# A change to a kernel

A Trainium2 kernel in raw Bass. Each change is traced through the code before it is run; then its result is given, and at the end why.

## The inputs

From the reference program:

~~~python
D_MODEL = 1024
BATCH = 1
SEQ = 256
DEPTH = 2
DEC_BATCH = 8
DEC_SEQ = 4
PAST_LEN = 2048
PAGE_SIZE = 128
MIX_WIDTH = D_MODEL
CONV_WIDTH = MIX_WIDTH // 2
CONV_K = 3
DN_HEADS = 4
DN_HEAD_DIM = (MIX_WIDTH - CONV_WIDTH) // DN_HEADS
DN_WIDTH = DN_HEADS * DN_HEAD_DIM
DN_CONV_K = 4
DN_CHUNK = 64
D_FF = 2816
N_EXPERTS = 8
TOP_K = 2
D_EXPERT = D_FF // 2
N_DENSE = (DEPTH + 1) // 2
N_MOE = DEPTH // 2
DEEPNORM_ALPHA = (2.0 * DEPTH) ** 0.25
DEEPNORM_BETA = (8.0 * DEPTH) ** -0.25
LN_EPS = 1e-5
RMS_EPS = 1e-6
OFF_CB = 0
OFF_CC = OFF_CB + CONV_WIDTH
OFF_CH = OFF_CC + CONV_WIDTH
OFF_QKV = OFF_CH + CONV_WIDTH
OFF_Z = OFF_QKV + 3 * DN_WIDTH
OFF_BETA = OFF_Z + DN_WIDTH
OFF_A = OFF_BETA + DN_HEADS
P_TOTAL = OFF_A + DN_HEADS
kernel_name = 'hymba_conv_gdn_deepnorm_adaln_step'
F32 = jnp.float32
_drawn_inputs = setup_inputs
def setup_inputs(seed: int = 0) -> dict:
    key = jax.random.key(seed)
    ks = jax.random.split(key, 32)
    nrm = jax.random.normal
    d = D_MODEL
    dt = jnp.exp(jax.random.uniform(ks[10], (DEPTH, DN_HEADS), F32, np.log(1e-3), np.log(1e-1)))
    return {
        'x_prompt': nrm(ks[0], (BATCH, SEQ, d), F32),
        'x_sample': nrm(ks[1], (DEC_BATCH, DEC_SEQ, d), F32),
        'state_conv': nrm(ks[2], (DEPTH, DEC_BATCH, CONV_K - 1, CONV_WIDTH), F32),
        'state_dn_conv': nrm(ks[3], (DEPTH, DEC_BATCH, DN_CONV_K - 1, 3 * DN_WIDTH), F32),
        'state_dn': 0.1 * nrm(ks[4], (DEPTH, DEC_BATCH, DN_HEADS, DN_HEAD_DIM, DN_HEAD_DIM), F32),
        'c_prompt': nrm(ks[5], (BATCH, d), F32),
        'c_sample': nrm(ks[6], (DEC_BATCH, d), F32),
        'w_in': nrm(ks[7], (DEPTH, d, P_TOTAL), F32) * d ** -0.5,
        'conv_w': nrm(ks[8], (DEPTH, CONV_K, CONV_WIDTH), F32) * CONV_K ** -0.5,
        'dn_conv_w': nrm(ks[9], (DEPTH, DN_CONV_K, 3 * DN_WIDTH), F32) * DN_CONV_K ** -0.5,
        'a_log': jnp.log(jax.random.uniform(ks[11], (DEPTH, DN_HEADS), F32, 1.0, 16.0)),
        'dt_bias': dt + jnp.log(-jnp.expm1(-dt)),
        'dn_norm_w': 1.0 + 0.02 * nrm(ks[12], (DEPTH, DN_HEAD_DIM), F32),
        'w_out': nrm(ks[13], (DEPTH, MIX_WIDTH, d), F32) * MIX_WIDTH ** -0.5 * DEEPNORM_BETA,
        'w_ada': nrm(ks[14], (DEPTH, d, 6 * d), F32) * d ** -0.5 * 0.2,
        'b_ada': 0.02 * nrm(ks[15], (DEPTH, 6 * d), F32),
        'ln_g': 1.0 + 0.02 * nrm(ks[16], (DEPTH, 2, d), F32),
        'ln_b': 0.02 * nrm(ks[17], (DEPTH, 2, d), F32),
        'w_ff_gate': nrm(ks[18], (N_DENSE, d, D_FF), F32) * d ** -0.5,
        'w_ff_up': nrm(ks[19], (N_DENSE, d, D_FF), F32) * d ** -0.5,
        'w_ff_down': nrm(ks[20], (N_DENSE, D_FF, d), F32) * D_FF ** -0.5 * DEEPNORM_BETA,
        'w_router': nrm(ks[21], (N_MOE, d, N_EXPERTS), F32) * d ** -0.5,
        'b_router': 0.01 * nrm(ks[22], (N_MOE, N_EXPERTS), F32),
        'w_exp_gate': nrm(ks[23], (N_MOE, N_EXPERTS, d, D_EXPERT), F32) * d ** -0.5,
        'w_exp_up': nrm(ks[24], (N_MOE, N_EXPERTS, d, D_EXPERT), F32) * d ** -0.5,
        'w_exp_down': nrm(ks[25], (N_MOE, N_EXPERTS, D_EXPERT, d), F32) * D_EXPERT ** -0.5 * DEEPNORM_BETA,
    }
def setup_inputs(seed=0):
    import zlib
    import numpy as np
    out = dict(_drawn_inputs(seed))
    spreads = {}
    factors = {'dn_norm_w': 7.359, 'b_router': 4.078}
    for name, (base, spread) in spreads.items():
        noise = np.random.default_rng([zlib.crc32(name.encode()), seed]).standard_normal(out[name].shape)
        drawn = base * np.exp(spread * noise) if base else spread * noise
        out[name] = jnp.asarray(drawn.astype(out[name].dtype))
    for name, factor in factors.items():
        out[name] = (out[name] * factor).astype(out[name].dtype)
    return out
~~~

## The kernel

This version passes the check below. Parts that the changes do not touch are left out, as marked.

~~~python
from contextlib import ExitStack
import concourse.bass as bass
from concourse import mybir
F32 = mybir.dt.float32
F32R = mybir.dt.float32r
ALU = mybir.AluOpType
ACT = mybir.ActivationFunctionType
AX_X = mybir.AxisListType.X
P = 128
D = 1024
KT = D // P
NP_ = 256
# ... lines 13 to 15 left out
N = NP_ + NS
# ... lines 17 to 29 left out
NE = 8
DX = FF // 2
XT = DX // P
# ... lines 33 to 48 left out
GRP = {'A': (2, 3, [0, 1, 2, 3]), 'B': (6, 7, [4, 5, 6, 7])}
XCB = -(-DX // 256)
XUP = 2 * XCB
XD_K = [6, XT - 6]
XDB = D // 256
XB = XUP + 2 * XDB
XRAW = 8
XSPLIT = 4
TT = 96
NTT = N // TT
DENSE = 2
CAPS = [min(N, 2 * N // (r + 1)) for r in range(NE)]
CAPS = [c + c % 2 for c in CAPS]
# ... lines 62 to 74 stand in the diff
        SPREAD.append(P // _rest)
    else:
        SLOTS.append((_r, SLOT_OFF[_r], CAPS[_r]))
# ... lines 78 to 90 stand in the diff
        if r < DENSE:
            for b in range(XB):
                if b < XUP:
# ... lines 94 to 99 stand in the diff
                    out.append((r, b, 4, CHUNK[b // 4] * P))
# ... lines 101 to 103 left out
def columns(i, w_):
    step = 512 // SPREAD[i]
    return [(a, min(a + step, w_)) for a in range(0, w_, step)]
def boxes(i, w_):
    cs = columns(i, w_)
    wide = cs[0][1] - cs[0][0]
    last = cs[-1][1] - cs[-1][0]
    n_ = SLOTS[i][2]
    if last == wide:
        return [(n_ * len(cs), 0, wide)]
    return [(n_ * len(cs), 0, last), (n_ * (len(cs) - 1), last, wide)]
# ... lines 115 to 117 left out
def halves_of(n_):
    return sum(len(TILES[DENSE + x // 2]) for x in range(n_))
# ... lines 120 to 126 stand in the diff
FIRST3 = (7, 0)
def paired(l, c):
# ... lines 129 to 134 left out
    last = []
    def more_ada(n=1):
        for _ in range(n):
# ... lines 138 to 301 left out
Y_BANKS = {(0, 0): 3, (1, 0): 7, (2, 0): 5, (0, 1): 2, (1, 1): 0, (2, 1): 1}
Y_AT = {8: (0, 0), 9: (1, 0), 11: (2, 0), 12: (0, 1), 15: (1, 1), 16: (2, 1)}
Y_ROWS = [min(P, N - c * P) for c in range(3)]
# ... lines 305 to 366 left out
        elif s[0] in ('pt', 'wo') and s[3] == 0:
# ... lines 368 to 371 left out
DOWN_BANKS = ((0, 1), (7, 2))
UP_CB = FF // 256
UP_ROUNDS = UP_CB // 3
DOWN_K = [8, 8, 6]
# ... lines 376 to 416 left out
HOMES = [home_of(*x) for x in THREE]
# ... lines 418 to 442 left out
def rep(ap, at, n):
    a = ap.unsqueeze(at)
    shape = list(a.shape)
    shape[at] = n
    return a.broadcast_to(shape)
def program(nc, ins, outs, steps=None):
    steps = STEPS if steps is None else steps
    with ExitStack() as ctx:
        def sb(name, shape, dt=F32):
            return ctx.enter_context(nc.sbuf_tensor(name, shape, dt))
        sems = {}
        def S(name):
            if name not in sems:
                sems[name] = ctx.enter_context(nc.semaphore(name))
            return sems[name]
        bank = [ctx.enter_context(nc.psum_tensor(f"bank{i}", [P, 512], F32)) for i in range(8)]
# ... lines 459 to 475 left out
        ident = sb("ident", [P, P])
# ... lines 477 to 480 left out
        mask_at = (nc.sbuf_base + 63) // 64 * 64
# ... lines 482 to 503 left out
        limit = nc.sbuf_usable_end
        def at(name, off, shape, dt=F32):
# ... lines 506 to 572 left out
        X = nc.alloc_sbuf_tensor_at("X", [P, NU, P], F32, offset=hi_at)
# ... lines 574 to 593 left out
        WTM = at("WTM", TT_O + KT * N + 2 * N, [P, 2, NS])
# ... lines 595 to 603 left out
        def at_m(name, off, shape, dt=F32):
            n = 1
            for x in shape[1:]:
                n *= x
            assert mask_at + 4 * (off + n) <= limit, (name, mask_at + 4 * (off + n) - limit)
            return nc.alloc_sbuf_tensor_at(name, shape, dt, offset=mask_at + 4 * off)
# ... lines 610 to 623 left out
        YSH = at_m("YSH", 2048, [P, 2, D], F32R)
        YSL = at_m("YSL", 4096, [P, 2, D], F32R)
# ... lines 626 to 628 left out
        hi_x = list(hi)
        for i in (2, 3):
            hi_x.append(at_m(f"hi{i}", o, [P, BLK], F32R)); o += BLK
        ST = at_m("ST", o, [P, len(SLOTS), N], F32R); o += len(SLOTS) * N
        UG = at_m("UG", o, [P, KT, NSLOT])
        GLB = at_m("GLB", o, [P, 2, D])
        ZO = at_m("ZO", o + 2 * D, [P, 3, D]); o += KT * NSLOT
        OH = at_m("OH", o, [TT, NTT, NSLOT], F32R)
# ... lines 637 to 643 left out
        HRX = nc.alloc_sbuf_tensor_at("HRX", [P, XT, WMAX], F32, offset=uh_at)
# ... lines 645 to 647 left out
        IOTA = at_m("IOTA", o, [TT, WMAX]); o += WMAX
        IDX = at_m("IDX", o, [P, NE]); o += NE
        PR = at_m("PR", o, [TT, NTT, NE]); o += NTT * NE
        EQ = at_m("EQ", o, [TT, NTT, NE]); o += NTT * NE
        SELP = at_m("SELP", o, [TT, 2 * NTT + 1, NE]); o += (2 * NTT + 1) * NE
        SEL = SELP[:, NTT:2 * NTT, :]
# ... lines 654 to 671 stand in the diff
        def turned(r, ci):
# ... lines 673 to 675 left out
            for f in range(0, CHUNK[ci], 2):
                n_f = min(2, CHUNK[ci] - f)
                out.append((slice(4 * ci + f, 4 * ci + f + n_f), slice(0, w_),
# ... lines 679 to 684 stand in the diff
            dve.tensor_tensor(lo_x[g % XRAW][:, 0:XG[g][2] * XG[g][3]], x_raw(g),
                              hi_x[g % XSPLIT][:, 0:XG[g][2] * XG[g][3]].bitcast(F32),
                              ALU.subtract).then_inc(S("x_lo_made"), 1)
        def walk(fn):
            fills = [0] * 8
            for i, s in enumerate(steps):
# ... lines 691 to 700 left out
        def _(sp):
# ... lines 702 to 714 left out
            def step(s, i, base):
# ... lines 716 to 760 left out
                elif k == 'ffn':
# ... lines 762 to 779 left out
                    for r in range(0, 2):
                        for b in range(6):
# ... lines 782 to 784 left out
                            sp.wait_ge(S(name), r * 6 + (v - 6))
                            src = wd[k0 * P:(k0 + kk) * P, bass.ds((r * 2 + b // 3) * 256, 256)]
                            sp.dma_start(dst(n + b, kk), src.rearrange("(k p) n -> p k n", p=P)).then_inc(
                                S(f"raw_full{(n + b) % RAW}"), 16)
                    for b in range(12):
# ... lines 790 to 800 stand in the diff
                        elif g < XRAW:
                            sp.wait_ge(S("x_added"), 4)
                        else:
                            sp.wait_ge(S("x_mm"), g - XRAW + 1)
# ... lines 805 to 824 left out
            def then(ins_):
                count[0] += 1
                ins_.then_inc(S("pool_step"), 1)
                pool.wait_ge(S("pool_step"), count[0])
# ... lines 829 to 895 left out
        def _(pe):
# ... lines 897 to 903 left out
            def tiles(base, b, t, m, kt, xh, xl, start=True, stop=True, nth=1, last=True):
                s_ = half_of(m)
                wh = hi[s_][:, 0:kt * 256].rearrange("p (k n) -> p k n", k=kt)
# ... lines 907 to 909 left out
                             xh[:, k, :], xl[:, k, :], start and k == 0, stop and k == kt - 1)
                return mm
            def x_tiles(b, t, g, xh, xl, start=True, stop=True):
                _, _, kk, w_ = XG[g]
                wh = hi_x[g % XSPLIT][:, 0:kk * w_].rearrange("p (k n) -> p k n", k=kk)
                wl = lo_x[g % XRAW][:, 0:kk * w_].rearrange("p (k n) -> p k n", k=kk)
                for k in range(kk):
                    mm = mm3(bank[b][:, 0:N], wh[:, k, t * P:t * P + P], wl[:, k, t * P:t * P + P],
                             xh[:, k, :], xl[:, k, :], start and k == 0, stop and k == kk - 1)
                return mm
            def slot_tiles(out, g, xh, xl, start, stop):
                _, _, kk, w_ = XG[g]
                wh = hi_x[g % XSPLIT][:, 0:kk * w_].rearrange("p (k n) -> p k n", k=kk)
                wl = lo_x[g % XRAW][:, 0:kk * w_].rearrange("p (k n) -> p k n", k=kk)
                for k in range(kk):
                    pe.matmul(out, xh[:, k, :], wh[:, k, :], start=start and k == 0, stop=False)
                    pe.matmul(out, xh[:, k, :], wl[:, k, :], start=False, stop=False)
                    mm = pe.matmul(out, xl[:, k, :], wh[:, k, :], start=False, stop=stop and k == kk - 1)
                return mm
            def rest_block(g):
                r, b, kk, w_ = XG[g]
# ... lines 931 to 933 left out
                pe.wait_ge(S(f"x_full{g % XRAW}"), 16 * (g // XRAW + 1))
# ... lines 935 to 948 left out
                else:
# ... lines 950 to 953 left out
                    if first and h == 0:
                        pe.wait_ge(S("y_scaled"), DENSE * XDB)
# ... lines 956 to 959 left out
                for k in range(kk):
                    for q, (c0, c1) in enumerate(columns(i, w_)):
# ... lines 962 to 967 stand in the diff
            def sum_part(x, src, first=False, last=False):
# ... lines 969 to 1012 left out
            def step(s, i, base):
# ... lines 1014 to 1410 left out
                elif k == 'moe':
# ... lines 1412 to 1426 left out
                    for q in range(QTR):
# ... lines 1428 to 1431 left out
                        for d in (2 * q, 2 * q + 1):
# ... lines 1433 to 1439 stand in the diff
                            pe.wait_ge(read[7], base[7] + 1)
# ... lines 1441 to 1444 left out
# ... lines 1445 to 1460 stand in the diff
                    turn_u(3)
                    for v, u in enumerate(UG_ORDER):
                        d, c0, c1 = u // 2, UG_CUT[u % 2], UG_CUT[u % 2 + 1]
                        if v == 0:
# ... lines 1465 to 1468 left out
# ... lines 1469 to 1475 stand in the diff
# ... lines 1476 to 1488 left out
                    def slot_masks(i):
# ... lines 1490 to 1504 left out
                        if i == len(SLOTS) - 1:
                            for c in range(NTT):
                                mm = pe.matmul(bank[6 + i % 2][0:1 + NSEQ, N + 8:N + 8 + w_], seqs[0:TT, c // 2, :],
                                               OH[:, c, off:off + w_].bitcast(F32), start=(c == 0), stop=(c == NTT - 1))
# ... lines 1509 to 1514 stand in the diff
                            pe.wait_ge(S("dg_made"), 1)
                            for c in range(NTT):
                                mm = pe.matmul(bank[1][:, c * TT:c * TT + TT], ones[0:TT, :],
                                               DG[:, r, c, :], start=True, stop=True)
                            mm.then_inc(S("gb_summed"), 1)
                        rest_due(g)
                        pe.wait_ge(S("x_lo_made"), g + 1)
                        if g == 1:
                            pe.wait_ge(S("ug_read_act"), KT)
                            pe.wait_ge(S("ug_read_dve"), KT)
                        if b < XUP:
# ... lines 1526 to 1529 left out
                        else:
                            cb = (b - XUP) // 2
                            k0 = XD_K[0] * (b % 2)
                            if b < XUP + 2:
# ... lines 1534 to 1539 stand in the diff
                                mm = x_tiles(4 + 2 * (cb % 2) + t, t, g, XHH[:, k0:k0 + kk, :], XHL[:, k0:k0 + kk, :],
                                             b % 2 == 0, b % 2 == 1)
                        mm.then_inc(S("x_mm"), 1)
# ... lines 1543 to 1562 left out
                    def turn_rest(r, ci):
# ... lines 1564 to 1573 left out
                        for j, fs in enumerate(rest_tiles(i, ci)):
                            w_ = SLOTS[i][2] * len(fs)
                            mm = pe.transpose(bank[(0 if ci == 2 else 4) + j][:, 2 * P:2 * P + w_],
# ... lines 1577 to 1597 stand in the diff
                        pe.wait_ge(read[3], base[3] + j)
# ... lines 1599 to 1620 left out
                    for g in range(XFIRST[DENSE], NX):
                        r, b, kk, w_ = XG[g]
                        rs = r - DENSE
                        rest_due(g)
                        pe.wait_ge(S("x_lo_made"), g + 1)
                        if b == 0:
                            pe.wait_ge(S("ugl_made"), rs + 1)
                        if g == XFIRST[DENSE]:
# ... lines 1629 to 1631 left out
                            pe.wait_ge(S("y_scaled"), DENSE * XDB)
# ... lines 1633 to 1678 left out
        def _(act):
# ... lines 1680 to 1685 left out
            def hi_part(m):
                n, cols = SPLITS[m]
# ... lines 1688 to 1693 stand in the diff
                    act.wait_ge(S("x_mm"), g - XSPLIT + 1)
                act.activation(hi_x[q][:, 0:XG[g][2] * XG[g][3]], x_raw(g), ACT.Copy).then_inc(S("x_hi_made"), 1)
            def past_in(l):
                act.dma_start(SIN[0:24, 0:QT * P], ins['state_dn_conv'][l].rearrange("s k c -> (s k) c")).then_inc(S("past_loaded"), 16)
                act.dma_start(SIN[0:16, QT * P:], ins['state_conv'][l].rearrange("s k c -> (s k) c")).then_inc(S("past_loaded"), 16)
            def scale_x(ab):
                for d in range(KT):
                    op = act.activation(xT[:, d, :], xT[:, d, :], ACT.Identity, bias=ab[:, 1, d:d + 1],
                                        scale=ab[:, 0, d:d + 1])
# ... lines 1703 to 1713 left out
            def step(s, i, base):
# ... lines 1715 to 1954 left out
                elif k == 'ffn':
# ... lines 1956 to 1977 left out
                    for b in range(2 * UP_CB, FFN_BLOCKS):
# ... lines 1979 to 1984 left out
                        if x in (3, 6, 9):
                            q = x // 3 - 1
# ... lines 1987 to 1993 stand in the diff
                        v = slice(x // NTT * 512, x // NTT * 512 + 512)
# ... lines 1995 to 2001 stand in the diff
# ... lines 2002 to 2005 left out
                    for u in range(0, 2 * KT, 2):
                        v = UG_ORDER.index(u)
                        act.wait_ge(S("ug_full"), v + 1)
# ... lines 2009 to 2017 stand in the diff
                            act.wait_ge(S("gb_summed"), r + 1)
                            act.copy(GB[:, :], bank[1][:, 0:N]).then_inc(S("gb_made"), 1)
                        if b < XUP and b % 2 == 0:
                            act.wait_ge(S("x_mm"), g + 1)
# ... lines 2022 to 2024 left out
                        elif b < XUP:
                            act.wait_ge(S("xhf_made"), r * XCB + (j + 1))
                            act.activation(XHH[:, 2 * j:2 * j + n_t, :], XHF[:, 0:n_t, :], ACT.Copy).then_inc(S("xhh_made"), 1)
# ... lines 2028 to 2104 left out
                    for c in range(3):
# ... lines 2106 to 2109 left out
                        act.activation(RS[0:n_, c:c + 1], RS[0:n_, c:c + 1], ACT.Exp, scale=-0.5).then_inc(S("ln_rstd"), 1)
# ... lines 2111 to 2113 left out
                        store(dst, ZO[0:Y_ROWS[c], c, :], "y_stored")
# ... lines 2115 to 2120 stand in the diff
            count_u = [0]
            def then(ins_):
                count[0] += 1
                ins_.then_inc(S("dve_step"), 1)
                dve.wait_ge(S("dve_step"), count[0])
# ... lines 2126 to 2181 left out
            def step(s, i, base):
# ... lines 2183 to 2600 left out
                elif k == 'ffn':
# ... lines 2602 to 2628 left out
                    for cb in range(4):
# ... lines 2630 to 2640 left out
                        for t in range(2):
# ... lines 2642 to 2644 left out
                            if (cb, t) == (3, 0):
                                last.then_inc(S("x_added"), 1)
                        last.then_inc(S(f"down_read{cb % 2}"), 1)
                    dve.wait_ge(S("down_read1"), 3)
                    dve.nop().then_inc(S("x_added"), 1)
                elif k == 'moe':
# ... lines 2651 to 2657 stand in the diff
                    def first_of(src, top, dst):
                        then(dve.tensor_tensor(EQ[:, :, :], src, rep(top, 2, NE), ALU.is_equal))
                        then(dve.tensor_tensor(EQ[:, :, :], EQ[:, :, :], rep(IDX[0:TT, :], 1, NTT), ALU.mult))
# ... lines 2661 to 2672 stand in the diff
                        dve.tensor_tensor(UTL[:, x % NTT, v], bank[x][0:TT, :], UTH[:, x % NTT, v].bitcast(F32),
# ... lines 2674 to 2680 stand in the diff
                    then(dve.tensor_reduce(NLE[:, :], RNX[:, :, :], AX_X, ALU.add))
# ... lines 2682 to 2687 left out
                    def onehot(r):
                        dve.tensor_tensor(OH[:, :, SLOT_OFF[r]:SLOT_OFF[r] + CAPS[r]], rep(IOTA[:, 0:CAPS[r]], 1, NTT),
                                          rep(POSR[:, :, r], 2, CAPS[r]), ALU.is_equal).then_inc(S("onehot_made"), 1)
# ... lines 2691 to 2693 left out
                    onehot(DENSE + 1)
# ... lines 2695 to 2707 stand in the diff
                        then(dve.tensor_reduce(top, PR[:, :, :], AX_X, ALU.add))
# ... lines 2709 to 2715 stand in the diff
                        op.then_inc(S("dg_made"), 1)
                    dve.wait_ge(S("x_scaled"), 2 * l + 2)
                    dve.wait_ge(S("u_split"), QTR * (l + 1))
                    for u in range(1, 2 * KT, 2):
                        v = UG_ORDER.index(u)
                        dve.wait_ge(S("ug_full"), v + 1)
# ... lines 2722 to 2736 stand in the diff
                            dve.wait_ge(S("x_mm"), g + 1)
# ... lines 2738 to 2744 left out
                            dve.nop().then_inc(S("xhf_made"), 1)
# ... lines 2746 to 2872 left out
~~~

## The check

Each version is built for the chip and then run in the instruction-level simulator with its race detector on. The run must end, and the outputs must be finite and agree with the reference within bounds. A version can fail by a data race, a semaphore race, a deadlock, NaN or inf, wrong values, a read of memory that it has not written, or a refusal by the build. The simulator fills memory that was never written with NaN and refuses most reads of bytes that still belong to an earlier tile.

## Change 1, to the kernel above

~~~diff
--- before.py
+++ after.py
@@ -62,13 +62,24 @@
 SLOTS = []
 SLOT_OFF = {}
 SPREAD = []
+WMAX = max(CAPS[DENSE:])
+SHARED = NE
+TAIL = P // 4
+SHARED_FROM = {DENSE: P + TAIL, DENSE + 1: P}
+assert 2 * N - 3 * (SHARED_FROM[DENSE] + 1) <= SHARED_FROM[DENSE + 1]
+for _r in SHARED_FROM:
+    assert CAPS[_r] - SHARED_FROM[_r] <= TAIL
+    CAPS[_r] = SHARED_FROM[_r]
 for _r in range(DENSE, NE):
+    if _r == NE - 1:
+        SLOT_OFF[SHARED] = sum(w_ for _, _, w_ in SLOTS)
+        SHARED_SLOT = len(SLOTS)
+        SLOTS.append((SHARED, SLOT_OFF[SHARED], TAIL))
+        SPREAD.append(P // TAIL)
     SLOT_OFF[_r] = sum(w_ for _, _, w_ in SLOTS)
     _rest = CAPS[_r] - P
-    assert _rest <= P // 2
+    assert _rest <= TAIL
     if _rest > 0:
-        _rest = P // 4 if _rest <= P // 4 else P // 2
-        CAPS[_r] = P + _rest
         SLOTS.append((_r, SLOT_OFF[_r] + _rest, P))
         SPREAD.append(1)
         SLOTS.append((_r, SLOT_OFF[_r], _rest))
@@ -78,13 +89,20 @@
         SPREAD.append(1)
 NSLOT = sum(w_ for _, _, w_ in SLOTS)
 TILES = {r: [i for i, t in enumerate(SLOTS) if t[0] == r] for r in range(DENSE, NE)}
-WMAX = max(CAPS[DENSE:])
-UG_CUT = (0, 336, NSLOT)
+UG_CUT = (0, SLOT_OFF[DENSE + 2], NSLOT)
 UG_ORDER = [0, 2, 4, 1, 3, 5, *range(6, 2 * (D // 128))]
 CHUNK = [4, 4, 3]
 DOWN = [(0, 0), (0, 1), (1, 0), (1, 1), (0, 2), (1, 2)]
 SUP = 4 * len(CHUNK)
 SB = SUP + len(DOWN)
+SHARED_AT = {(0, b): (x,) for x, b in enumerate((1, 3, 5, 7, 8, 10))}
+SHARED_AT.update({(1, b): (6 + b,) for b in range(12)})
+ROUTER_PE = ("logits_made", "logits_turned", "placed")
+ROUTER_DVE = ("logits_shifted", "sel_made", "experts_ranked")
+SHARED_ACT = ("gate0", "gate1", "turned0", "gate2", "turned1", "turned2", "high0", "high1")
+SHARED_DVE = ("ranked", "hidden0", "hidden1", "hidden2", "low0", "low1")
+SHARED_TURN = {5: 0, 9: 1, 13: 2}
+SHARED_TURN_BANK = (6, 6, 4)
 def x_blocks():
     out = []
     for r in range(NE):
@@ -94,6 +112,11 @@
                     out.append((r, b, KT, min(256, DX - b // 2 * 256)))
                 else:
                     out.append((r, b, XD_K[b % 2], 256))
+                for x in SHARED_AT.get((r, b), ()):
+                    if x < SUP:
+                        out.append((SHARED, x, 4, CHUNK[x // 4] * P))
+                    else:
+                        out.append((SHARED, x, CHUNK[DOWN[x - SUP][1]], 512))
         else:
             for b in range(SB):
                 if b < SUP:
@@ -120,7 +143,7 @@
 XG = x_blocks()
 NX = len(XG)
 XFIRST = [next(g for g, t in enumerate(XG) if t[0] == r) for r in range(NE)]
-REST = [g for g, t in enumerate(XG) if t[0] >= DENSE and len(TILES[t[0]]) > 1]
+REST = [g for g, t in enumerate(XG) if DENSE <= t[0] < NE and len(TILES[t[0]]) > 1]
 REST_AHEAD = 2
 def lows_due(g):
     return [x for x in (g + 2, g + 3) if x < NX and x - g == (2 if x in REST else 3)]
@@ -654,18 +677,24 @@
         SE2 = at_m("SE2", o, [TT, NTT, NE]); o += NTT * NE
         POSM = at_m("POSM", o, [TT, NTT, NE]); o += NTT * NE
         POSR = at_m("POSR", o, [TT, NTT, NE]); o += NTT * NE
-        GATR = at_m("GATR", o, [TT, NTT, NE]); o += NTT * NE
+        GATR = at_m("GATR", o, [TT, NTT, NE + 1]); o += (NTT + 1) * NE
         PP = at_m("PP", o, [TT, NTT, NE, NE]); o += NTT * NE * NE
         RNK = at_m("RNK", o, [TT, NE, NE]); o += NE * NE
         RNX = at_m("RNX", o, [TT, NE, NE]); o += NE * NE
         KEY = at_m("KEY", o, [TT, NE]); o += NE
         NLE = at_m("NLE", o, [TT, NE]); o += NE
         RED = at_m("RED", o, [TT, 8]); o += 8
-        EID = at_m("EID", o, [TT, NE], mybir.dt.int32); o += NE
+        EID = at_m("EID", o, [TT, NE + 1], mybir.dt.int32); o += 2 * NE
+        OVER = at_m("OVER", o, [TT, NE + 1]); o += 2 * NE
         GSL = at_m("GSL", o, [P, len(SLOTS)]); o += len(SLOTS)
         SO = at_m("SO", o, [1 + NSEQ, CAPS[NE - 1]]); o += CAPS[NE - 1]
+        SHX = at_m("SHX", o, [P, 2, P])
+        YHX = at_m("YHX", o, [P, 2 * P], F32R); o += 2 * P
+        YLX = at_m("YLX", o, [P, 2 * P], F32R); o += 2 * P
+        HRS = at_m("HRS", o, [P, XT, TAIL]); o += XT * TAIL
         MT9 = at_m("MT9", 2048 + D, [1 + NSEQ, D])
         G7 = at_m("G7", 4096 + D, [P, D])
+        print("at_m end", mask_at+4*o, "limit", limit, "free floats", (limit-mask_at-4*o)//4)
         block = ctx.enter_context(nc.Block())
         def x_raw(g):
             return raw_x[g % XRAW][:, 0:XG[g][2] * XG[g][3]]
@@ -679,6 +708,9 @@
                             bank[b0 + f // 2][:, 0:n_f * w_].rearrange("p (f w) -> p f w", f=n_f)))
             return out
         def x_lo(dve, g):
+            if XG[g][0] == SHARED:
+                dve.nop().then_inc(S("x_lo_made"), 1)
+                return
             dve.wait_ge(S("x_hi_made"), g + 1)
             if g in REST:
                 dve.wait_ge(S("rest_mm"), REST.index(g) + 1)
@@ -790,11 +822,15 @@
                         owner.append(('lo', m + b))
                 elif k == 'moe':
                     wg, wu, wd = ins['w_exp_gate'], ins['w_exp_up'], ins['w_exp_down']
+                    eids = {}
                     for g, (r, b, kk, w_) in enumerate(XG):
                         if g == 0:
-                            sp.wait_ge(S("experts_ranked"), 1)
+                            sp.wait_ge(S("router_dve"), ROUTER_DVE.index("experts_ranked") + 1)
                         if b == 0:
-                            eid = sp.value_load(EID[0:1, r:r + 1], min_val=0, max_val=NE - 1)
+                            if r == SHARED:
+                                sp.wait_ge(S("shared_dve"), 1)
+                            eids[r] = sp.value_load(EID[0:1, r:r + 1], min_val=0, max_val=NE - 1)
+                        eid = eids[r]
                         if g < RAW:
                             name, v = slot_freed(g)
                             sp.wait_ge(S(name), v)
@@ -962,6 +998,41 @@
                         mm = pe.matmul(bank[to][n_ * q:n_ * q + n_, 0:c1 - c0], x_[:, k, :], w[:, k, c0:c1],
                                        start=first and k == 0, stop=last and k == kk - 1)
                 mm.then_inc(S("rest_mm"), 1)
+            def shared_block(g):
+                r, b, kk, w_ = XG[g]
+                i, off = SHARED_SLOT, SLOT_OFF[SHARED]
+                pe.wait_ge(S(f"x_full{g % XRAW}"), 16 * (g // XRAW + 1))
+                if b == 6:
+                    pe.wait_ge(S("y_scaled"), XDB)
+                if b < SUP:
+                    ci, up, half = b // 4, b // 2 % 2, b % 2
+                    x_, to = UG[:, 4 * half:4 * half + 4, off:off + TAIL], 4 + up
+                    first, last = half == 0, half == 1
+                    if first and ci > 0 and up:
+                        pe.wait_ge(S("shared_dve"), SHARED_DVE.index(f"hidden{ci - 1}") + 1)
+                    elif first and ci > 0:
+                        pe.wait_ge(S("shared_act"), SHARED_ACT.index(f"gate{ci - 1}") + 1)
+                else:
+                    h, q = DOWN[b - SUP]
+                    x_, to = HRS[:, 4 * q:4 * q + kk, :], 6 + h
+                    first, last = q == 0, q == 2
+                    pe.wait_ge(S("shared_act"), SHARED_ACT.index("turned2" if q == 2 else "turned1") + 1)
+                w = x_raw(g).rearrange("p (k n) -> p k n", k=kk)
+                for k in range(kk):
+                    for q, (c0, c1) in enumerate(columns(i, w_)):
+                        mm = pe.matmul(bank[to][TAIL * q:TAIL * q + TAIL, 0:c1 - c0], x_[:, k, :], w[:, k, c0:c1],
+                                       start=first and k == 0, stop=last and k == kk - 1)
+                mm.then_inc(S("x_mm"), 1)
+                if b in SHARED_TURN:
+                    ci = SHARED_TURN[b]
+                    to = SHARED_TURN_BANK[ci]
+                    pe.wait_ge(S("shared_dve"), SHARED_DVE.index(f"hidden{ci}") + 1)
+                    if ci == 0:
+                        pe.wait_ge(S("st_read"), len(SLOTS))
+                    if ci == 2:
+                        pe.wait_ge(S("shared_act"), SHARED_ACT.index("gate2") + 1)
+                    n_ = TAIL * CHUNK[ci]
+                    pe.transpose(bank[to][:, 2 * P:2 * P + n_], SHX[0:n_, 1, :], ident[0:n_, 0:n_]).then_inc(S("shared_turned"), 1)
             def rest_due(g):
                 if g + REST_AHEAD in REST:
                     rest_block(g + REST_AHEAD)
@@ -1433,7 +1504,7 @@
                             mm = pe.matmul(bank[6][32 * (d % 4):32 * (d % 4) + 32, 0:N], WR[:, d, :], U32[:, d, :],
                                            start=(d < 4), stop=(d >= 4))
                         if q == QTR - 1:
-                            mm.then_inc(S("logits_made"), 1)
+                            mm.then_inc(S("router_pe"), 1)
                         if q == 0:
                             turn_u(0)
                         if q == 1:
@@ -1445,16 +1516,16 @@
                     for c in range(NTT):
                         mm = pe.matmul(bank[7][0:TT, NE * c:NE * c + NE], pb[:, c * TT:c * TT + TT], sel[:, 0:NE],
                                        start=False, stop=(c == NTT - 1))
-                    mm.then_inc(S("logits_turned"), 1)
+                    mm.then_inc(S("router_pe"), 1)
                     turn_u(1, (1, 2))
                     spin(5, 0, 10)
-                    pe.wait_ge(S("sel_made"), 1)
+                    pe.wait_ge(S("router_dve"), ROUTER_DVE.index("sel_made") + 1)
                     v = bank[6][0:TT, 4 * NE:8 * NE]
                     pe.matmul(v, tri[0:TT, 0:TT], SELP[:, NTT:2 * NTT + 1, :].rearrange("p c j -> p (c j)"), start=True, stop=False)
                     for x in (2, 1, 0):
                         mm = pe.matmul(v, ones[0:TT, 0:TT], SELP[:, x:x + NTT + 1, :].rearrange("p c j -> p (c j)"),
                                        start=False, stop=(x == 0))
-                    mm.then_inc(S("placed"), 1)
+                    mm.then_inc(S("router_pe"), 1)
                     for b in (3, 4, 5):
                         fill(base, b)
                     turn_u(2)
@@ -1469,7 +1540,7 @@
                             pe.wait_ge(S("utl_made"), 1)
                             pe.wait_ge(S("onehot_made"), 2)
                         if v == 3:
-                            pe.wait_ge(S("onehot_made"), NE - DENSE)
+                            pe.wait_ge(S("onehot_made"), NE - DENSE + 1)
                         if 3 <= v < 6:
                             pe.wait_ge(S("uth_made"), v + 1)
                             pe.wait_ge(S("utl_made"), v + 1)
@@ -1509,6 +1580,10 @@
                         mm.then_inc(S("st_full"), 1)
                     for g in range(XFIRST[DENSE]):
                         r, b, kk, w_ = XG[g]
+                        if r == SHARED:
+                            rest_due(g)
+                            shared_block(g)
+                            continue
                         j = b // 2
                         if b == XUP - 2:
                             pe.wait_ge(S("x_gate_read"), r * XCB + j)
@@ -1534,6 +1609,13 @@
                                 pe.wait_ge(S("xh_split"), r * XCB + (XD_K[0] // 2 if b == XUP else XCB))
                             if r == 0 and b == XUP:
                                 pe.wait_ge(S("st_read"), len(SLOTS))
+                            if b == XUP:
+                                pe.wait_ge(S("shared_act"), SHARED_ACT.index("gate1" if r == 0 else "turned2") + 1)
+                                pe.wait_ge(S("shared_dve"), SHARED_DVE.index("hidden0" if r == 0 else "hidden2") + 1)
+                            if b == XUP + 2 and r == 0:
+                                pe.wait_ge(S("shared_act"), SHARED_ACT.index("turned0") + 1)
+                            elif b == XUP + 2:
+                                pe.wait_ge(S("shared_dve"), SHARED_DVE.index("low1") + 1)
                             if b % 2 == 0 and (cb > 1 or r > 0):
                                 pe.wait_ge(S("y_scaled"), r * XDB + (cb - 1))
                             for t in range(2):
@@ -1577,21 +1659,23 @@
                                               HFX[0:w_, 1, j * P:j * P + P], ident[0:w_, 0:w_])
                         mm.then_inc(S("rest_turned"), 1)
                     def scatter(r, pair, banks):
+                        extra = TILES[r][1:] + ([SHARED_SLOT] if r == DENSE + 1 else [])
                         for x, b in enumerate(banks):
                             d = 2 * pair + x
                             i = TILES[r][0]
                             w_ = SLOTS[i][2]
                             pe.matmul(bank[b][:, 0:N], YSH[0:w_, 0, d * P:d * P + P], ST[0:w_, i, :], start=True, stop=False)
                             mm = pe.matmul(bank[b][:, 0:N], YSL[0:w_, 0, d * P:d * P + P], ST[0:w_, i, :],
-                                           start=False, stop=(len(TILES[r]) == 1))
-                        for i in TILES[r][1:]:
+                                           start=False, stop=(not extra))
+                        for i in extra:
                             w_ = SLOTS[i][2]
+                            yh, yl = (YHX[:, :], YLX[:, :]) if i == SHARED_SLOT else (YSH[:, 1, :], YSL[:, 1, :])
                             for x, b in enumerate(banks):
                                 d = 2 * pair + x
                                 step = 512 // SPREAD[i]
                                 q, c = d % 4 * P // step * w_, d // 4 * step + d * P % step
-                                pe.matmul(bank[b][:, 0:N], YSH[q:q + w_, 1, c:c + P], ST[q:q + w_, i, :], start=False, stop=False)
-                                mm = pe.matmul(bank[b][:, 0:N], YSL[q:q + w_, 1, c:c + P], ST[q:q + w_, i, :],
+                                pe.matmul(bank[b][:, 0:N], yh[q:q + w_, c:c + P], ST[q:q + w_, i, :], start=False, stop=False)
+                                mm = pe.matmul(bank[b][:, 0:N], yl[q:q + w_, c:c + P], ST[q:q + w_, i, :],
                                                start=False, stop=True)
                         mm.then_inc(S("sc_full"), 1)
                     def gate_rows(j):
@@ -1688,6 +1772,9 @@
                 act.wait_ge(S(f"raw_full{n % RAW}"), 16 * (n // RAW + 1))
                 act.activation(hi[half_of(m)][:, 0:cols], raw[:, n % RAW, 0:cols], ACT.Copy).then_inc(S("hi_made"), 1)
             def x_hi(g):
+                if XG[g][0] == SHARED:
+                    act.nop().then_inc(S("x_hi_made"), 1)
+                    return
                 q = g % XSPLIT
                 act.wait_ge(S(f"x_full{g % XRAW}"), 16 * (g // XRAW + 1))
                 if g >= XSPLIT:
@@ -1987,7 +2074,7 @@
                             act.wait_ge(S(f"down_read{q % 2}"), q // 2 + 2)
                             squares(2 * q, 2)
                 elif k == 'moe':
-                    act.wait_ge(S("logits_made"), 1)
+                    act.wait_ge(S("router_pe"), ROUTER_PE.index("logits_made") + 1)
                     act.copy(pb[:, 0:N], bank[6][:, 0:N]).then_inc(S("logits_copied"), 1)
                     def ut_hi(x):
                         act.wait_ge(S("ut_full"), x + 1)
@@ -1995,7 +2082,7 @@
                         act.copy(UTH[:, x % NTT, v], bank[x][0:TT, :]).then_inc(S("uth_made"), 1)
                     for x in range(3):
                         ut_hi(x)
-                    act.wait_ge(S("logits_shifted"), 1)
+                    act.wait_ge(S("router_dve"), ROUTER_DVE.index("logits_shifted") + 1)
                     act.activation(PR[:, :, :], PR[:, :, :], ACT.Exp).then_inc(S("router_exp"), 1)
                     for x in range(3, 6):
                         ut_hi(x)
@@ -2009,9 +2096,33 @@
                         act.copy(UG[:, u // 2, 0:UG_CUT[1]], bank[v % 6][:, 0:UG_CUT[1]]).then_inc(S("ug_read_act"), 1)
                         if u in (6, 10, 14):
                             x_hi((u - 6) // 4)
+                    def shared_act(g):
+                        b, w_ = XG[g][1], XG[g][3]
+                        if b in (1, 5, 9):
+                            act.wait_ge(S("x_mm"), g + 1)
+                            if b > 1:
+                                act.wait_ge(S("shared_dve"), SHARED_DVE.index(f"hidden{b // 4 - 1}") + 1)
+                            for n_, c0, c1 in boxes(SHARED_SLOT, w_):
+                                op = act.activation(SHX[0:n_, 0, c0:c1], bank[4][0:n_, c0:c1], ACT.Silu)
+                            op.then_inc(S("shared_act"), 1)
+                        if b in SHARED_TURN:
+                            ci = SHARED_TURN[b]
+                            n_ = CHUNK[ci]
+                            act.wait_ge(S("shared_turned"), ci + 1)
+                            act.activation(HRS[:, 4 * ci:4 * ci + n_, :],
+                                           bank[SHARED_TURN_BANK[ci]][:, 2 * P:2 * P + TAIL * n_].rearrange(
+                                               "p (f w) -> p f w", f=n_), ACT.Copy).then_inc(S("shared_act"), 1)
+                        if b in (16, 17):
+                            h = b - 16
+                            act.wait_ge(S("x_mm"), g + 1)
+                            act.activation(YHX[:, P * h:P * h + P], bank[6 + h][:, 0:P], ACT.Copy,
+                                           scale=GSL[:, SHARED_SLOT:SHARED_SLOT + 1]).then_inc(S("shared_act"), 1)
                     for g in range(XFIRST[DENSE]):
                         r, b, kk, w_ = XG[g]
                         x_hi(g + 3)
+                        if r == SHARED:
+                            shared_act(g)
+                            continue
                         j = b // 2
                         n_t = w_ // P
                         if b == XUP - 2:
@@ -2115,6 +2226,7 @@
             walk(step)
             for name, v in stores.items():
                 act.wait_ge(S(name), v)
+            print("sems", len(sems))
         @block.vector
         def _(dve):
             count = [0]
@@ -2651,7 +2763,7 @@
                     for j in range(NE):
                         dve.memset(IDX[:, j:j + 1], float(NE - j))
                     dve.memset(SELP[:, :, :], 0.0)
-                    dve.wait_ge(S("logits_turned"), 1)
+                    dve.wait_ge(S("router_pe"), ROUTER_PE.index("logits_turned") + 1)
                     lg = bank[7][0:TT, 0:NTT * NE].rearrange("p (c j) -> p c j", c=NTT)
                     top, red = RED[:, 0:NTT], RED[:, NTT:2 * NTT]
                     then(dve.tensor_reduce(top, lg, AX_X, ALU.max))
@@ -2661,12 +2773,12 @@
                         then(dve.tensor_reduce(red, EQ[:, :, :], AX_X, ALU.max))
                         then(dve.tensor_tensor(dst[:, :, :], EQ[:, :, :], rep(red, 2, NE), ALU.is_equal))
                     first_of(lg, top, SEL)
-                    dve.tensor_tensor(PR[:, :, :], lg, rep(top, 2, NE), ALU.subtract).then_inc(S("logits_shifted"), 1)
+                    dve.tensor_tensor(PR[:, :, :], lg, rep(top, 2, NE), ALU.subtract).then_inc(S("router_dve"), 1)
                     then(dve.scalar_tensor_tensor(SE2[:, :, :], SEL[:, :, :], -3.0e38, lg, ALU.mult, ALU.add))
                     then(dve.tensor_reduce(top, SE2[:, :, :], AX_X, ALU.max))
                     first_of(SE2[:, :, :], top, SE2)
                     then(dve.tensor_tensor(SEL[:, :, :], SEL[:, :, :], SE2[:, :, :], ALU.add))
-                    dve.nop().then_inc(S("sel_made"), 1)
+                    dve.nop().then_inc(S("router_dve"), 1)
                     def ut_lo(x):
                         dve.wait_ge(S("uth_made"), x + 1)
                         v = slice(x // NTT * 512, x // NTT * 512 + 512)
@@ -2674,7 +2786,7 @@
                                           ALU.subtract).then_inc(S("utl_made"), 1)
                     ut_lo(0)
                     ut_lo(1)
-                    dve.wait_ge(S("placed"), 1)
+                    dve.wait_ge(S("router_pe"), ROUTER_PE.index("placed") + 1)
                     idx = IDX[0:TT, :]
                     then(dve.scalar_tensor_tensor(KEY[:, :], bank[6][0:TT, 7 * NE:8 * NE], float(NE), idx, ALU.mult, ALU.add))
                     then(dve.tensor_tensor(RNX[:, :, :], rep(KEY[:, :], 1, NE), rep(KEY[:, :], 2, NE), ALU.is_le))
@@ -2695,13 +2807,28 @@
                     ut_lo(2)
                     for r in range(DENSE + 2, NE):
                         onehot(r)
+                    tail = OH[:, :, SLOT_OFF[SHARED]:SLOT_OFF[SHARED] + TAIL]
+                    other = PP[:, :, 0:TAIL // NE, :].rearrange("p c a b -> p c (a b)")
+                    for r, to in ((DENSE, tail), (DENSE + 1, other)):
+                        op = dve.tensor_tensor(to, rep(IOTA[:, SHARED_FROM[r]:SHARED_FROM[r] + TAIL], 1, NTT),
+                                               rep(POSR[:, :, r], 2, TAIL), ALU.is_equal)
+                    then(op)
+                    dve.tensor_tensor(tail, tail.bitcast(F32), other, ALU.add).then_inc(S("onehot_made"), 1)
                     then(dve.tensor_tensor(RNX[:, :, :], RNK[:, :, :], rep(idx, 1, NE), ALU.mult))
                     then(dve.tensor_reduce(RED[:, :], RNX[:, :, :], AX_X, ALU.add))
-                    dve.tensor_scalar(EID[:, :], RED[:, :], -1.0, float(NE), ALU.mult, ALU.add).then_inc(S("experts_ranked"), 1)
+                    dve.tensor_scalar(EID[:, 0:NE], RED[:, :], -1.0, float(NE), ALU.mult, ALU.add).then_inc(S("router_dve"), 1)
                     for x in range(3, 6):
                         ut_lo(x)
                     for q in range(QTR):
                         u_low(l, q)
+                    big = OVER[:, NE:NE + 1]
+                    pick = RED[:, DENSE + 1:DENSE + 2]
+                    then(dve.tensor_tensor(OVER[:, 0:NE], RNK[:, DENSE, :], KEY[:, :], ALU.mult))
+                    then(dve.tensor_reduce(big, OVER[:, 0:NE], AX_X, ALU.add))
+                    then(dve.tensor_scalar(big, big, NE * SHARED_FROM[DENSE] + NE + 0.5, None, ALU.is_gt))
+                    then(dve.tensor_tensor(OVER[:, 0:1], RED[:, DENSE:DENSE + 1], pick, ALU.subtract))
+                    then(dve.scalar_tensor_tensor(OVER[:, 0:1], OVER[:, 0:1], big, pick, ALU.mult, ALU.add))
+                    dve.tensor_scalar(EID[:, NE:NE + 1], OVER[:, 0:1], -1.0, float(NE), ALU.mult, ALU.add).then_inc(S("shared_dve"), 1)
                     def gates():
                         dve.wait_ge(S("router_exp"), 1)
                         then(dve.tensor_tensor(PR[:, :, :], PR[:, :, :], SEL[:, :, :], ALU.mult))
@@ -2709,7 +2836,9 @@
                         then(dve.reciprocal(top, top))
                         then(dve.tensor_tensor(PR[:, :, :], PR[:, :, :], rep(top, 2, NE), ALU.mult))
                         then(dve.tensor_tensor(PP[:, :, :, :], rank_of, rep(PR[:, :, :], 2, NE), ALU.mult))
-                        then(dve.tensor_reduce(GATR[:, :, :], PP[:, :, :, :], AX_X, ALU.add))
+                        then(dve.tensor_reduce(GATR[:, :, 0:NE], PP[:, :, :, :], AX_X, ALU.add))
+                        then(dve.tensor_tensor(GATR[:, :, NE], GATR[:, :, DENSE], GATR[:, :, DENSE + 1], ALU.subtract))
+                        then(dve.scalar_tensor_tensor(GATR[:, :, NE], GATR[:, :, NE], big, GATR[:, :, DENSE + 1], ALU.mult, ALU.add))
                         for c in range(NTT):
                             op = dve.tensor_tensor(DG[:, :, c, :], rep(ident[0:TT, 0:TT], 1, DENSE),
                                                    rep(GATR[:, c, 0:DENSE], 2, TT), ALU.mult)
@@ -2722,15 +2851,35 @@
                         dve.tensor_copy(UG[:, u // 2, UG_CUT[1]:UG_CUT[2]],
                                         bank[v % 6][:, 0:UG_CUT[2] - UG_CUT[1]]).then_inc(S("ug_read_dve"), 1)
                         if u == 3:
-                            dve.wait_ge(S("experts_ranked"), 1)
+                            dve.wait_ge(S("router_dve"), ROUTER_DVE.index("experts_ranked") + 1)
                             gates()
                         if u in (9, 13):
                             x_lo(dve, (u - 9) // 4)
                     x_lo(dve, 2)
+                    def shared_dve(g):
+                        b, w_ = XG[g][1], XG[g][3]
+                        if b in (3, 7, 11):
+                            ci = b // 4
+                            dve.wait_ge(S("x_mm"), g + 1)
+                            dve.wait_ge(S("shared_act"), SHARED_ACT.index(f"gate{ci}") + 1)
+                            if ci > 0:
+                                dve.wait_ge(S("shared_turned"), ci)
+                            for n_, c0, c1 in boxes(SHARED_SLOT, w_):
+                                op = dve.tensor_tensor(SHX[0:n_, 1, c0:c1], SHX[0:n_, 0, c0:c1], bank[5][0:n_, c0:c1], ALU.mult)
+                            op.then_inc(S("shared_dve"), 1)
+                        if b in (16, 17):
+                            h = b - 16
+                            v = slice(P * h, P * h + P)
+                            dve.wait_ge(S("shared_act"), SHARED_ACT.index(f"high{h}") + 1)
+                            dve.scalar_tensor_tensor(YLX[:, v], bank[6 + h][:, 0:P], GSL[:, SHARED_SLOT:SHARED_SLOT + 1],
+                                                     YHX[:, v].bitcast(F32), ALU.mult, ALU.subtract).then_inc(S("shared_dve"), 1)
                     for g in range(XFIRST[DENSE]):
                         r, b, kk, w_ = XG[g]
                         for x in lows_due(g):
                             x_lo(dve, x)
+                        if r == SHARED:
+                            shared_dve(g)
+                            continue
                         j = b // 2
                         n_t = w_ // P
                         if b < XUP and b % 2 == 1:
~~~

### Trace

1. Inventory, in diff order.
- Slot table: the overflow of ranks 2 and 3 moves into one shared 32-wide slot. This touches CAPS, SLOTS, SPREAD, WMAX, UG_CUT.
- SHARED_AT and x_blocks: 18 shared blocks enter XG. REST excludes SHARED.
- SBUF: GATR, EID, OVER, SHX, YHX, YLX, HRS, plus a print.
- x_lo and x_hi: nops stand in for shared blocks.
- Sync queue: `eids`, and a wait on shared_dve.
- PE: shared_block on banks 4 to 7, merged router semaphores, scatter extras, new waits at XUP.
- ACT: shared_act. DVE: tail one-hot, OVER, gates, shared_dve.

2. Slot table. N = 288, so the initial CAPS are 288, 288, 192, 144, 116, 96, 82, 72. WMAX = 192 is taken before the cut. SHARED_FROM is {2:160, 3:128}, and the assert gives 576 - 483 = 93 <= 128. The slots are (2,32,128), (2,0,32), (3,160,128), (4,288,116), (5,404,96), (6,500,82), (8,582,32), (7,614,72). NSLOT = 686 and SHARED_SLOT = 6. UG_CUT is (0,288,686); the second part is 398 columns, under one bank's 512. `IOTA[:, 160:192]` ends exactly at WMAX.

3. Can both ranks overflow into the tail together? Rank 2 above 160 forces ranks 0 and 1 to at least 161 each, which leaves rank 3 at most 93. The sum of the two one-hots therefore never mixes experts. The selection test is KEY > 8*160 + 8.5 = 1288.5. A count of 160 with idx 8 gives 1288, and a count of 161 with idx 1 gives 1289. The threshold separates them exactly.

4. One-hot count: six experts plus the tail make 7, and PE waits `NE - DENSE + 1` = 7 at v == 3. The trips v = 0 to 2 need only columns 0 to 287, which are ranks 2 and 3, covered by the wait for 2. The in-place add into the tail follows `then(op)`. This closes.

5. OVER and RED: `pick` and `big` are formed with `then` before gates() rewrites RED[:, 0:3]. EID[8] is written before shared_dve reaches 1, and the sync queue waits for that before `value_load`. GATR needs 27 floats and 32 are reserved. OVER and EID need 9 and 16 are reserved.

6. SHX shares bytes with YHX, since `o` is not advanced between them. Does YHX overwrite a live SHX? YHX is first written at shared b = 16 after `x_mm` g + 1. The last SHX transpose is on PE after b = 13, and it had waited hidden2, which is the last read of SHX row 0. Per the Trainium skill's TensorE page, matmuls complete in program order, so the overlay is ordered.

7. Space: UG loses 256 floats and OH loses 96. The additions are 8 + 8 + 16 + 256 + 256 + 352 = 896. The growth is 544 floats, 2176 bytes. The limit's total depends on left-out lines.

8. Banks. Gate goes to bank 4, up to bank 5, down to banks 6 and 7.
- x = 0 arrives at g = 2, after g = 1 waited for all ug_read.
- x = 4 waits gate0, x = 6 waits hidden0 and y_scaled 4, x = 8 waits gate1, x = 10 waits hidden1.
- Main XUP at r = 0 waits gate1 and hidden0; at r = 1 it waits turned2 and hidden2. XUP + 2 waits turned0, then low1.
- The transpose for ci = 2 goes to bank 4, so it does not clear the written bits of the open down group in bank 6. Down b = 12 waits turned1.
- The bank plan closes on the printed lines. Where st_read is produced is left out.

9. Event order. ACT increments in the order gate0 (b 1), gate1 and turned0 (b 5), gate2 and turned1 (b 9), turned2 (b 13), high0, high1, matching the tuple. DVE gives ranked, hidden0 to hidden2, low0, low1. DVE at b = 7 waits shared_turned 1, which PE issues after b = 5 once hidden0 is there. No cycle appears here.

10. Scatter: for the shared slot step = 128, q = 32*(d % 4) and c = 128*(d // 4). This matches down half h = d // 4 with column box d % 4. YHX is [P, 256], so both halves fit.

11. The nops. Blocks run (0,0), (0,1), S0, (0,2), (0,3), S1. On DVE, x_lo(1) at u = 13 is a tensor_tensor of up to 2048 elements with `.then_inc(S("x_lo_made"), 1)`. After the u = 15 copy comes x_lo(2), which is `dve.nop().then_inc(S("x_lo_made"), 1)` with no wait of its own. PE at g = 1 waits x_lo_made >= 2. Is the second unit necessarily x_lo(1)'s? The Trainium skill's PSUM page says a nop is a sequencer instruction: its increment can fire once prior instructions are dispatched, and is not a completion signal. Counts from x_lo(0) and the nop can therefore give 2 while x_lo(1) is still writing.

12. Is there a wait between that orders them? The u = 15 step waits ug_full, a PE event not tied to x_lo(1). The copy is an engine instruction and does not hold the nop. ACT has the same shape: x_hi(1) at u = 10 and the nop of x_hi(2) at u = 14, while DVE's x_lo(1) waits `x_hi_made >= 2`. A middle trip: at g = 1 ACT issues x_hi(4), and at g = 2 x_hi(5) is a nop for S1. Waits between these concern xhf_made and not x_hi(4).

13. Two of the visible nops elsewhere: sel_made follows a `then`, which waits for completion, and the x_added nop follows `dve.wait_ge(S("down_read1"), 3)`. Those increments come after a completed write. The new ones share a counter with in-flight writers and lack such a wait.

14. Weighing. Slot arithmetic, threshold, bank plan and overlay hold. The open places are the unseen st_read producer, the space total, and the nop increments on x_hi_made and x_lo_made. The nops are the one defect that the printed lines support: a wait that a different increment can meet. It bites only if the detector gives nops the sequencer's ordering, so a pass remains well possible. The forecast is a semaphore race on these counters.

Verdict before the run: it fails with a semaphore race (chance of passing: 45 in 100).

### Result

The version failed with a semaphore race.

~~~text
SemaphoreRace: Activation (I-11892) increments semaphore 242:x_hi_made from 2 to 3 and is not ordered after DVE (I-14484)'s wait for it >= 2, which can be met by Activation (I-11887) (incremented it to 2) and also by this update: on hardware the wait may pass after either.
~~~

## Trying a fix

Steps 11 and 12 found this fault. The increment from 2 to 3 is the nop of `x_hi(2)`; the one to 2 is the copy of `x_hi(1)`, and the DVE wait for 2 is that of `x_lo(1)`. Each nop, `x_lo_made` included, must follow the `g` increments before it.

~~~diff
--- before.py
+++ after.py
@@ -710,4 +710,5 @@
         def x_lo(dve, g):
             if XG[g][0] == SHARED:
+                dve.wait_ge(S("x_lo_made"), g)
                 dve.nop().then_inc(S("x_lo_made"), 1)
                 return
@@ -1774,4 +1775,5 @@
             def x_hi(g):
                 if XG[g][0] == SHARED:
+                    act.wait_ge(S("x_hi_made"), g)
                     act.nop().then_inc(S("x_hi_made"), 1)
                     return
~~~

Blocks are split in ascending order with one increment each, so the count before block `g` is exactly `g`, produced by the same engine, and neither wait can deadlock. Each nop then comes after every increment that an earlier wait counted. No space or bank changes. The risk is a second fault that the race hid, such as in the left-out producers of `st_read` and `y_scaled`, or in the shared slot's values; a pass is more likely than not. Chance of passing: 74 in 100.

The patched version passed the check.

The pass confirms that the two waits close the race; the patched version was not run on a chip. The patch cures the fault and keeps the whole shared slot. At each shared block ACT and DVE now wait until their earlier splits have completed. The try's "must" is stricter than the rule: a nop is also safe where it is ordered after the wait that its increment could meet, as at `x_hi(5)`. Some of those waits repeat an order already present, and the `x_lo_made` wait, tested only with the other, is not proven needed.

## Why change 1 failed

The Trainium skill's PSUM page gives the deciding rule: a nop's increment can fire once earlier instructions are dispatched, not completed. Before the change every increment of these counters sat on the splitting instruction itself, on a strict FIFO engine. By the skill page a chip is exposed too: DVE could subtract a `hi_x` half not yet written (not run).

The trace in hindsight. The forecast was right. Steps 11 and 12 decided it. Step 12 names the reported pair; step 11's `x_lo_made` case has the same form and is likely a second instance, though no message named it.

Step 12 is false in its middle trip: "Waits between these concern xhf_made and not x_hi(4)". At g = 1 `lows_due(1)` is [4], so DVE waits `x_hi_made` >= 5, which includes `x_hi(4)`, before its `xhf_made` nop. ACT waits for that nop before `x_hi(5)`, so this trip is ordered. Step 13's general statement that the new nops lack such a wait is too wide for the same reason.

Step 14's doubt about how the detector treats nops is settled. The space total and the `st_read` producer rested on left-out lines; the patched version touches neither, and it passed.

To carry over. When a skipped iteration keeps a shared counter in step with a nop, check whether an earlier engine instruction's increment of that counter can still be in flight. The nop is safe when it is ordered after the increments that a wait counts, or after that wait itself. Trace the waits through the other engine before calling each trip open or closed.
